# A change to a kernel

A Trainium2 kernel in Tile. Each change is traced through the code before it is run; then its result is given, and at the end why.

## The inputs

From the reference program:

~~~python
D_MODEL = 1024
BATCH = 1
SEQ = 4096
DEPTH = 1
D_MIX = D_MODEL
D_ATTN = D_MIX // 2
D_POOL = D_MIX - D_ATTN
HEAD_DIM = 64
N_Q_HEADS = D_ATTN // HEAD_DIM
N_KV_HEADS = 2
Q_PER_KV = N_Q_HEADS // N_KV_HEADS
D_KV = N_KV_HEADS * HEAD_DIM
WINDOW = 128
BLOCK = 128
N_BUCKETS = 32
MAX_DISTANCE = 128
POOL_WINDOWS = (2, 4, 8, 16)
N_POOL_GROUPS = len(POOL_WINDOWS)
POOL_GROUP = D_POOL // N_POOL_GROUPS
D_IN = 2 * D_ATTN + 2 * D_KV + 2 * D_POOL
EPS = 1e-6
NEG = -1e30
kernel_name = "hymba_bidir_swa_pool_hybrid"
_drawn_inputs = setup_inputs
def setup_inputs(seed: int = 0) -> dict:
    key = jax.random.key(seed)
    ks = jax.random.split(key, 10)
    f32 = jnp.float32
    x = jax.random.normal(ks[0], (BATCH, SEQ, D_MODEL), f32)
    pre_norm_g = 1.0 + 0.05 * jax.random.normal(ks[1], (DEPTH, D_MODEL), f32)
    w_in = jax.random.normal(ks[2], (DEPTH, D_MODEL, D_IN), f32) * D_MODEL ** -0.5
    rel_bias = 0.5 * jax.random.normal(ks[3], (N_BUCKETS, N_Q_HEADS), f32)
    attn_sink = 0.5 * jax.random.normal(ks[4], (DEPTH, N_Q_HEADS), f32)
    pool_w = jax.random.normal(ks[5], (DEPTH, N_POOL_GROUPS, POOL_GROUP, POOL_GROUP), f32) * POOL_GROUP ** -0.5
    pool_scale = 1.0 + 0.1 * jax.random.normal(ks[6], (DEPTH, D_POOL), f32)
    w_out = jax.random.normal(ks[7], (DEPTH, D_MIX, D_MODEL), f32) * D_MIX ** -0.5
    post_norm_g = 1.0 + 0.05 * jax.random.normal(ks[8], (DEPTH, D_MODEL), f32)
    return {"x": x, "pre_norm_g": pre_norm_g, "w_in": w_in, "rel_bias": rel_bias,
            "attn_sink": attn_sink, "pool_w": pool_w, "pool_scale": pool_scale,
            "w_out": w_out, "post_norm_g": post_norm_g}
def setup_inputs(seed=0):
    import zlib
    import numpy as np
    out = dict(_drawn_inputs(seed))
    spreads = {}
    factors = {'attn_sink': 8.0}
    for name, (base, spread) in spreads.items():
        noise = np.random.default_rng([zlib.crc32(name.encode()), seed]).standard_normal(out[name].shape)
        drawn = base * np.exp(spread * noise) if base else spread * noise
        out[name] = __import__('jax').numpy.asarray(drawn.astype(out[name].dtype))
    for name, factor in factors.items():
        out[name] = (out[name] * factor).astype(out[name].dtype)
    return out
~~~

## The kernel

This version passes the check below. Parts that the changes do not touch are left out, as marked.

~~~python
from contextlib import ExitStack
import numpy as np
import concourse.bass as bass
import concourse.tile as tile
from concourse import mybir
from concourse._compat import with_exitstack
F32 = mybir.dt.float32
F16 = mybir.dt.float16
BF16 = mybir.dt.bfloat16
I32 = mybir.dt.int32
AF = mybir.ActivationFunctionType
ALU = mybir.AluOpType
PSUM = bass.MemoryType.PSUM
DRAM = bass.MemoryType.DRAM
P = 128
# ... lines 16 to 18 left out
T = 512
NM = S // T
# ... lines 21 to 44 left out
class Steps:
# ... lines 46 to 67 left out
    def run(self):
# ... lines 69 to 77 left out
        free = dict.fromkeys(("PE", "DVE", "ACT", "POOL", "SP", "NET"), 0.0)
# ... lines 79 to 109 left out
        self.begun, self.end = begun, max(free.values())
        for n in sorted(range(n_steps), key=lambda n: (begun[n], n)):
            _, _, _, fn, args, _, _ = self.steps[n]
            fn(*args)
@with_exitstack
def hybrid_layer(ctx: ExitStack, tc, io, out):
    nc = tc.nc
    ctx.enter_context(nc.allow_low_precision("float16 pairs that carry a float32"))
    const = ctx.enter_context(tc.tile_pool(name="const", bufs=1))
    comm = ctx.enter_context(tc.tile_pool(name="comm", bufs=2))
    dram = ctx.enter_context(tc.tile_pool(name="dram", bufs=1, space=DRAM))
    gemm = ctx.enter_context(tc.tile_pool(name="gemm", bufs=1, space=PSUM))
    XB0 = const.tile([P, 8192], F16, name="xb0")
    XT0 = const.tile([P, 8192], F16, name="xt0")
    XB1 = const.tile([P, 8192], F16, name="xb1")
    NT = const.tile([P, 3 * D], F32, name="nt")
    g_pre = const.tile([P, KT], F32, name="g_pre")
    ones16 = const.tile([P, P], BF16, name="ones16")
    mhalf = const.tile([P, 1], F32, name="mhalf")
    wb_h = XB0[:, : 6 * D].rearrange("p (a k c) -> p a k c", a=6, k=KT)
    wb_l = XT0[:, : 6 * D].rearrange("p (a k c) -> p a k c", a=6, k=KT)
    bias = NT.rearrange("p (h k) -> p h k", h=NH)
    sw = const.tile([P, 18], F32, name="sw")
    sc = const.tile([P, 18], F32, name="sc")
    isc = const.tile([P, 18], F32, name="isc")
    cg = const.tile([P, 8], F32, name="cg")
    uf = const.tile([P, 1], F32, name="uf")
    gaf = const.tile([P, 1], F32, name="gaf")
    gs = const.tile([P, 1], F32, name="gs")
    gh = const.tile([P, 1], F32, name="gh")
    gsc = const.tile([P, KT], F32, name="gsc")
    cg0 = const.tile([P, 4], F32, name="cg0")
    com = const.tile([P, 1], F32, name="com")
    rat = const.tile([P, 2], F32, name="rat")
    invc = const.tile([P, NH], F32, name="invc")
    negc = const.tile([P, NH], F32, name="negc")
    nsink = const.tile([P, NH], F32, name="nsink")
    rowsc = const.tile([P, KT], F32, name="rowsc")
    sigma = const.tile([P, 1], F32, name="sigma")
    epss = const.tile([P, 1], F32, name="epss")
    psc = const.tile([P, 4], F32, name="psc")
    rs_scr = dram.tile([NM, T], F32, name="rs_scr")
    f_row = dram.tile([NH, 512], F32, name="f_row")
    f_scr = dram.tile([NH, FR + 1, NF], F32, name="f_scr")
    x_scr = dram.tile([NU, P, 2, 2, HK, UT], F16, name="x_scr")
    yp_scr = dram.tile([NB, P, 4, P], F32, name="yp_scr")
    ga_scr = dram.tile([NB, P, 4, P], F32, name="ga_scr")
    wb_scr = dram.tile([6, P, 2, D], F16, name="wb_scr")
    w_scr = dram.tile([8, P, 2, HK, 512], F16, name="w_scr")
    def scale_pow(dst, n2, floor, top):
        m2 = comm.tile([P, 1], F32, name="m2", tag="m2")
        nc.vector.tensor_reduce(out=m2, in_=n2, axis=mybir.AxisListType.XY, op=ALU.max)
        scale_of(dst, m2, floor, top)
    def scale_of(dst, m2, floor, top):
        m3 = comm.tile([P, 1], F32, name="m3", tag="m3")
        nc.vector.tensor_scalar(
            out=m3, in0=m2, scalar1=floor, scalar2=2.0 / (top * top), op0=ALU.max, op1=ALU.mult
        )
        m4 = comm.tile([P, 1], F32, name="m4", tag="m4")
        nc.vector.tensor_scalar(
            out=m4.bitcast(I32), in0=m3.bitcast(I32), scalar1=24, scalar2=127,
            op0=ALU.logical_shift_right, op1=ALU.bitwise_xor,
        )
        nc.vector.tensor_scalar(
            out=m4.bitcast(I32), in0=m4.bitcast(I32), scalar1=23, scalar2=None,
            op0=ALU.logical_shift_left,
        )
        src = m4 if dst.shape[-1] == 1 else m4.to_broadcast(list(dst.shape))
        nc.vector.tensor_scalar(out=dst, in0=src, scalar1=2.0**63, scalar2=None, op0=ALU.mult)
    with ExitStack() as actx:
        pa = actx.enter_context(tc.tile_pool(name="pa", bufs=1))
        psa = actx.enter_context(tc.tile_pool(name="psa", bufs=1, space=PSUM))
        GP, UU, GA = range(3)
        XT1 = pa.tile([P, 8192], F16, name="xt1")
        RAW = pa.tile([P, 4, D], F32, name="raw")
        wq = pa.tile([P, 21, 2, 2, HK, P], F16, name="wq")
        ubuf = pa.tile([P, 4, T + 24], F32, name="ubuf")
        sg = pa.tile([P, 4, T + 8], F32, name="sg")
        ident = pa.tile([P, P], F32, name="ident")
        onesf = pa.tile([P, P], F32, name="onesf")
# ... lines 190 to 195 stand in the diff
        yt = [pa.tile([P, T + 24], F32, name=f"yt{i}") for i in range(2)]
        ws = pa.tile([P, T + 24], F32, name="ws")
        pw = ws[:, :T].rearrange("p (j c) -> p j c", j=4)
        turns = dict.fromkeys(("sq", "n2", "wup"), 0)
        def turn(name):
            turns[name] += 1
            return turns[name] % 2
        def operand(tile):
            return tile.rearrange("p (u b v k t) -> p u b v k t", u=2, b=2, v=2, k=HK)
        def flat32(tile):
            return tile.bitcast(F32)
        xb = [operand(XB0), operand(XB1)]
        xt = [t.rearrange("p (o v k t) -> p o v k t", o=4, v=2, k=HK) for t in (XT0, XT1)]
        A11, A12, A21, A22, S1, S2, S3, S4 = range(8)
        slot = {}
        for q, places in ((GP, (4, 5, 6, 7, 6, 3, 20, 2)), (UU, (12, 13, 14, 15, 14, 11, 0, 10)),
                          (GA, (16, 17, 18, 19, 18, 8, 1, 9))):
            for op, i in enumerate(places):
                slot[q, op] = i
        wq32 = wq.bitcast(F32).rearrange("p n v s k c -> p n (v s k c)").rearrange(
            "p n (s c) -> p n s c", s=2
        )
        raws = {GP: wq32[:, 0:4], UU: wq32[:, 8:12],
                GA: RAW.rearrange("p n (s c) -> p n s c", s=2)}
        def raw_keys(q, i):
            if q == GA:
                return [f"RAW{i}"]
            i += 8 * (q == UU)
            return [f"w{i}h", f"w{i}l"]
        def tile_keys(q, si):
            a = si // 2
            return [f"tile{q}.{si}"] + raw_keys(q, 2 * a) + raw_keys(q, 2 * a + 1)
        def quarter_keys(q, i):
            return [f"tile{q}.{2 * (i // 2)}", f"tile{q}.{2 * (i // 2) + 1}"] + raw_keys(q, i)
        T1, T3, T2, T4 = range(4)
        M0, SL = 19.0, 2.65
        M1 = M0 + SL * 24 + 12.0
        EV = 25.0
        def start(m):
            return M1 + SL * 21 * (m - 1)
        st = Steps()
        do = st.add
        def dve(n):
            return 0.1 + n * 0.0012
        def act(n):
            return 0.2 + n * 0.00088
        def pool(n):
            return 0.15 + n * 0.0023
        def ld(key, dst, src, mb, r=(), w=()):
            do("SP", 0.45, key, nc.sync.dma_start, dst, src, r=r, w=w, dma=mb / 0.3)
        def t_scalar(eng, out, in0, s1, op0, s2=None, op1=None):
            if op1 is None:
                eng.tensor_scalar(out=out, in0=in0, scalar1=s1, scalar2=None, op0=op0)
            else:
                eng.tensor_scalar(out=out, in0=in0, scalar1=s1, scalar2=s2, op0=op0, op1=op1)
        V, G, A = nc.vector, nc.gpsimd, nc.scalar
        def tt(eng, out, in0, in1, op):
            eng.tensor_tensor(out=out, in0=in0, in1=in1, op=op)
        def stt(out, in0, scalar, in1, op0, op1):
            V.scalar_tensor_tensor(out=out, in0=in0, scalar=scalar, in1=in1, op0=op0, op1=op1)
        def first_use():
            A.activation(pa.tile([P, 1], F32, name="dummya"), mhalf, AF.Silu)
        def square(m, i, src):
            A.activation(src, src, AF.Square, scale=X_SQ, accum_out=ssq[m % 2][:, i : i + 1])
        def root(m, cs):
            s = ssq[m % 2][:, cs]
            t_scalar(G, s, s, EPS, ALU.add)
            tt(G, rs4[:, cs], s, mhalf.to_broadcast(list(s.shape)), ALU.pow)
        do("DVE", 0.3, -9, lambda: V.memset(mhalf, -0.5), w=["mhalf"])
        do("DVE", 0.3, -9, lambda: V.memset(ones16, 1.0), w=["ones"])
        do("POOL", 0.3, -9, lambda: G.memset(onesf, 1.0), w=["onesf"])
        do("ACT", 1.6, -9, first_use, r=["mhalf"])
        x_blk = [io["x"][b * P : (b + 1) * P, :] for b in range(NB)]
        xT = io["xT"].rearrange("(b k p) (m t) -> k p b m t", b=2, p=P, t=T)
        def w_src(si):
            return io["w_a"][si]
        def w_load(q, i, key):
            dst = raws[q][:, 2 * (i // 2) : 2 * (i // 2) + 2, i % 2]
            src = w_src((A_GP if q == GP else A_GA) + i).rearrange("p (k g) c -> p k (g c)", k=2)
            ld(key, dst, src, 0.5, w=[f"tile{q}.{i}"])
        row_t = {}
        def row_load():
            row_t["b"] = pa.tile([32, NH], F32, name="rbias")
            nc.sync.dma_start(row_t["b"], io["rel_bias"])
            row_t["o"] = yt[0][:32, :T]
            nc.sync.dma_start(row_t["o"], io["onehot"])
        def row_prod():
            row_t["p"] = psa.tile([NH, 512], F32, name="fp", tag="n20")
            nc.tensor.matmul(row_t["p"], row_t["b"], row_t["o"], start=True, stop=True)
        def row_keep():
            row_t["s"] = row_t["o"][:NH]
            A.copy(row_t["s"], row_t["p"])
        def row_store():
            nc.sync.dma_start(f_row, row_t["s"])
        do("SP", 0.9, -4.5, row_load, w=["row", "yt0"], dma=0.3)
        n0 = flat32(XB1).rearrange("p (k u b t) -> p k u b t", k=HK, u=2, b=2)
        bc = {}
        def tok(u):
            return slice(u * UT, u * UT + UT)
        for u in range(2):
            for c in range(HK):
                ld(-9 + 5.5 * u + 0.1 * c, n0[:, c, u], io["x0"][u, c], 0.25, w=[f"n0.{c}.{u}"])
            if u == 0:
                ld(-8.65, g_pre, io["g_pre"], 0.02, w=["gpre"])
                ld(-8.64, ident, io["ident"], 0.06, w=["ident"])
            for i in range(2):
                w_load(GP, 2 * u + i, -8 + 4 * u)
        def spread_tile(n, tag):
            return psa.tile([P, n], F32, name=f"sp{n}", tag=f"wup{tag}")
        def gain_most():
            g2 = comm.tile([P, KT], F32, name="g2", tag="g2")
            m2 = comm.tile([P, 1], F32, name="m2", tag="m2")
            tt(V, g2, g_pre, g_pre, ALU.mult)
            V.tensor_reduce(out=m2, in_=g2, axis=mybir.AxisListType.X, op=ALU.max)
            bc["m"] = m2
        def gain_spread():
            bc["g"] = spread_tile(P, 0)
            nc.tensor.matmul(bc["g"], bc["m"].to_broadcast([P, P]), ident, start=True, stop=True)
        def gain_scale():
            m2 = comm.tile([P, 1], F32, name="m2", tag="m2")
            V.tensor_reduce(out=m2, in_=bc.pop("g"), axis=mybir.AxisListType.X, op=ALU.max)
            scale_of(gs, m2, 1e-30, H_SCALE)
            t_scalar(V, gsc, g_pre, gs, ALU.mult)
            t_scalar(V, gh, gs, 1.0 / H_SCALE, ALU.mult)
        do("DVE", 0.5, -6, gain_most, r=["gpre"], w=["gmost"])
        def turn_over(n):
            t = psa.tile([P, 2, 2 * P], F32, name=f"idle{n}", tag="v")
            for _ in range(n):
                nc.tensor.matmul(t[:, 0, :P], ones16, ones16, start=True, stop=True,
                                 skip_group_check=True)
        do("PE", 5.5, -9, turn_over, 52, r=["ones"], w=["bankv", "turned"])
        do("PE", 0.3, -6, gain_spread, r=["ident", "gmost", "turned"], w=["bc", "spread0"])
        do("PE", 2.3, -6, turn_over, 40, r=["ones", "spread0"], w=["bankv"])
        do("DVE", 1.4, -6, gain_scale, r=["gpre"], w=["gs", "bc"])
        xsq = NT[:, : 2 * D].rearrange("p (k b t) -> p k b t", k=HK, b=2)
        def first_square(c):
            A.activation(xsq[:, c], n0[:, c, 0], AF.Square, scale=X_SQ)
        def first_add(c, d):
            tt(V, xsq[:, d], xsq[:, d], xsq[:, c], ALU.add)
        def first_fold():
            tt(V, xsq[:, 3, 0], xsq[:, 3, 0], xsq[:, 3, 1], ALU.add)
        def first_sum():
            bc["s"] = spread_tile(2, 1)
            for i in range(2):
                nc.tensor.matmul(
                    bc["s"][:, i : i + 1], xsq[:, 3, 0, i * P : (i + 1) * P], onesf[:, 0:1],
                    start=(i == 0), stop=True, skip_group_check=True,
                )
        def first_eps():
            t_scalar(V, ssq[0][:, 0:2], bc.pop("s"), EPS, ALU.add)
        def first_root(cs):
            tt(G, rs4[:, cs], ssq[0][:, cs], mhalf.to_broadcast([P, 2]), ALU.pow)
        def bc_new():
            bc[0] = psa.tile([P, T], F32, name="bc0", tag="wup0")
        def spread(m, i):
            nc.tensor.matmul(
                bc[m][:, i * P : (i + 1) * P], rs4[:, i : i + 1].to_broadcast([P, P]), ident,
                start=True, stop=True, skip_group_check=True,
            )
        def spread_all(m):
# ... lines 356 to 363 stand in the diff
                rows, rs_scr[m].rearrange("(o t) -> o t", o=1).to_broadcast([P, T])
            )
        def n_view(m, c):
            return NT[:, (c % 2) * D : (c % 2 + 1) * D].rearrange("p (b t) -> p b t", b=2)
        def norm(m, c, b):
            n = n_view(m, c)[:, b]
            k = HK * b + c
            stt(n, n, gsc[:, k : k + 1], bc[m], ALU.mult, ALU.mult)
        def norm_half(c, u):
            for b in range(2):
                n, k = n0[:, c, u, b], HK * b + c
                stt(n, n, gsc[:, k : k + 1], bc[0][:, tok(u)], ALU.mult, ALU.mult)
        def b_out(m, c, v, u=None):
            x = xb[m % 2][:, :, :, v, c, :]
            return x.rearrange("p u b t -> p b u t") if u is None else x[:, u]
        def b_in(m, c, u=None):
            if u is not None:
                return n0[:, c, u]
            return n_view(m, c).rearrange("p b (u t) -> p b u t", u=2)
        LOW0 = ((), ())
        def b_high(m, c, u=None):
            A.copy(b_out(m, c, 0, u), b_in(m, c, u))
        def b_low(m, c, u=None):
            tt(G if u is not None and c in LOW0[u] else V, b_out(m, c, 1, u), b_in(m, c, u), b_out(m, c, 0, u), ALU.subtract)
        ts = NT[:, 2 * D : 3 * D].rearrange("p (o t) -> p o t", o=4)
        def t_sums(m, c, eng):
            n = b_in(m, c)
            tt(eng, ts[:, 0:2], n[:, :, 1], n[:, 0], ALU.subtract)
            tt(eng, ts[:, 2], n[:, 1, 1], ts[:, 0], ALU.subtract)
            tt(eng, ts[:, 3], n[:, 1, 0], ts[:, 2], ALU.subtract)
        def t_out(m, c, v):
            return xt[m % 2][:, :, v, c, :]
        def t_high(m, c):
            A.copy(t_out(m, c, 0), ts)
        def t_low(m, c):
            tt(V, t_out(m, c, 1), ts, t_out(m, c, 0), ALU.subtract)
        do("POOL", 0.01, -4, bc_new, w=["bc"])
        for c in range(HK):
            do("ACT", act(512), -5 + 0.1 * c, first_square, c,
               r=[f"n0.{c}.0"], w=[f"xsq{c}"])
        for c, d in ((0, 1), (2, 3), (1, 3)):
            do("DVE", dve(512), -4, first_add, c, d, r=[f"xsq{c}"], w=[f"xsq{d}"])
        do("DVE", dve(256), -4, first_fold, w=["xsq3"])
        do("PE", 0.5, -4, first_sum, r=["onesf", "xsq3"], w=["wup1", "summed"])
        do("DVE", 0.2, -4, first_eps, w=["wup1", "ssq0"])
        do("POOL", 0.8, -3, first_root, slice(0, 2), r=["mhalf", "ssq0"], w=["rs0"])
        for i, t, k in ((2, xn1, "xn"), (3, NT[:, 2 * D : 3 * D], "ts")):
            ld(-2.5 + 0.1 * i, t, x_blk[i], 0.5, w=[k])
            do("ACT", 1.3, 14 + 0.1 * i, square, 0, i, t, w=[k, f"ssq0.{i}"])
        do("POOL", 1.0, -3, root, 0, slice(2, 4), r=["mhalf", "ssq0.2", "ssq0.3"], w=["rs1"])
        for u in range(2):
            for i in (2 * u, 2 * u + 1):
                do("PE", 0.3, -3, spread, 0, i, r=["ident", f"rs{u}", "bc"], w=[f"bc{i}"])
            k = (9.4, 19.5)[u]
            for c in range(HK):
                do("DVE", 0.85, k + 0.5 * c, norm_half, c, u,
                   r=["gs"] + [f"bc{i}" for i in (2 * u, 2 * u + 1)],
                   w=[f"n0.{c}.{u}"])
                do("ACT", act(512), k + 0.5 * c + 0.1, b_high, 0, c, u, r=[f"n0.{c}.{u}"],
                   w=[f"xb0.{c}.{u}h"])
                e, us = ("POOL", 1.4) if c in LOW0[u] else ("DVE", dve(512))
                do(e, us, k + 0.5 * c + 0.2, b_low, 0, c, u,
                   r=[f"n0.{c}.{u}", f"xb0.{c}.{u}h"], w=[f"xb0.{c}.{u}l"])
        for i in range(4):
            w_load(GA, i, 10 + 0.1 * i)
        n0s = [f"n0.{c}.{h}" for c in range(HK) for h in range(2)]
        def x_operands(m, c, key, eng):
            b = m % 2
            n = f"n{0 if m == 0 else 1}.{c if m == 0 else c % 2}"
            more = n0s if m == 1 else []
            if m:
                do("ACT", act(D), key, b_high, m, c, r=[n], w=[f"xb{b}.{c}h"] + more)
                do("DVE", dve(D), key + 0.5, b_low, m, c, r=[n, f"xb{b}.{c}h"], w=[f"xb{b}.{c}l"])
            e = G if eng == "POOL" else V
            us = pool(512) + 2 * pool(256) if eng == "POOL" else dve(512) + 2 * dve(256)
            do(eng, us, key, t_sums, m, c, e, r=[n], w=["ts"])
            do("ACT", act(D), key + 0.2, t_high, m, c, r=["ts"], w=[f"xt{b}.{c}h"])
            do("DVE", dve(D), key + 0.5, t_low, m, c, r=["ts", f"xt{b}.{c}h"], w=[f"xt{b}.{c}l"])
        n2_t = {}
        def w_square(raw, z):
# ... lines 444 to 489 left out
        def sum_weights(q, scale, group, key, step, eng, again=False):
# ... lines 491 to 514 left out
        for i, op, key in ((0, A11, 9.5), (1, A12, 12.5)):
# ... lines 516 to 530 left out
        for i, op, key in ((2, A21, 16.0), (3, A22, 17.0)):
# ... lines 532 to 574 left out
        cc = [pa.tile([P, 2, 2 * P], F32, name=f"cc{i}") for i in range(5)]
# ... lines 576 to 582 left out
        def plain(q, base):
            ops = {(0, 0): A11, (0, 1): A12, (1, 0): A21, (1, 1): A22}
            for n, (a, h) in enumerate(((0, 0), (1, 0), (0, 1), (1, 1))):
# ... lines 586 to 604 left out
                else:
# ... lines 606 to 609 left out
                    do("SP", 0.9, t + 1.0, ga_out, 0, a, h, cc[i], r=[f"cc{i}"], dma=0.9)
# ... lines 611 to 613 left out
        def quad(m, q, g):
# ... lines 615 to 646 left out
            def after(slot, c, ck, a, h):
# ... lines 648 to 651 left out
                else:
                    do("ACT", act(512) + 0.1, base + SL * slot + 1.0 - EV,
                       lambda: silu(c, c, a, GA), r=extra[q], w=[ck])
                    do("SP", 0.9, base + SL * slot + 2.0, ga_out, m, a, h, c, r=[ck], dma=0.9)
# ... lines 656 to 676 left out
            else:
# ... lines 678 to 680 left out
                do("SP", 0.9, base + SL * 9 + 1.0, ga_out, m, 1, 0, c, r=[ck], dma=0.9)
# ... lines 682 to 699 left out
            if m == NM - 1:
                e = cur[:, o + T : o + T + 8]
                tt(V, e, e, edge[:, j, 8:16], ALU.mult)
            stt(t[:, :K], cur[:, o : o + K], 1.0 / w, u[:, 8 : 8 + K], ALU.mult, ALU.subtract)
        def span_k(m):
            return (8 if m == 0 else 0), T + 8 * (m == NM - 1)
        def pool_gate(m, j):
            a, b = span_k(m)
            t = yt[j % 2][:, a:b]
            tt(G, t, t, sg[:, j, a:b], ALU.mult)
        def pool_store(m, j):
            t, b = yt[j % 2], m * BPM
            if m:
                nc.sync.dma_start(yp_scr[b - 1, :, j, P - 8 :], t[:, 0:8])
            nc.sync.dma_start(
                yp_scr[b : b + 3, :, j, :].rearrange("b p t -> p b t"),
                t[:, 8 : 8 + 3 * P].rearrange("p (b t) -> p b t", b=3),
            )
            n = P if m == NM - 1 else P - 8
            nc.sync.dma_start(yp_scr[b + 3, :, j, :n], t[:, 8 + 3 * P : 8 + 3 * P + n])
        def pooling(m, key):
            for j in range(4):
                a = j // 2
                yk = f"yt{j % 2}"
                do("DVE", (j + 2) * 0.73, key + 2.5 * j, pool_tile, m, j,
                   r=[f"u{a}0", f"u{a}1", "edge", "uh"], w=[yk, "ws"])
                do("POOL", pool(T), key + 2.5 * j + 2, pool_gate, m, j,
                   r=[f"sg{a}0", f"sg{a}1", "sh"], w=[yk])
                do("SP", 1.6, key + 2.5 * j + 4, pool_store, m, j, r=[yk], dma=0.9)
            if m < NM - 1:
                do("DVE", 0.2, key + 11, lambda: V.tensor_copy(ubuf[:, :, :16], ubuf[:, :, T : T + 16]),
                   r=[f"u{a}{h}" for a in range(2) for h in range(2)], w=["uh"])
                do("DVE", 0.2, key + 13, lambda: V.tensor_copy(sg[:, :, :8], sg[:, :, T : T + 8]),
                   r=[f"sg{a}{h}" for a in range(2) for h in range(2)], w=["sh"])
        for u in range(2):
            do("SP", 0.45, 60 + u, lambda u=u: nc.sync.dma_start(x_scr[u], xb[0][:, u]),
               r=[f"xb0.{c}.{h}{v}" for c in range(HK) for h in range(2) for v in "hl"], dma=3.5)
        norms(range(24, 28), 28, [tile_view(GA, i) for i in range(4)],
              [tile_keys(GA, i) for i in range(4)], "a4", slice(4, 8))
        def ga_flags():
            w_gates(cg[:, 4:8], slice(4, 8))
            t_scalar(V, gaf, sc[:, 4:5], GA_EVAC * H_SCALE, ALU.mult)
        do("DVE", 0.4, 46, ga_flags, r=["swa4"], w=["swga4"])
        plain_weights(GA, (sw[:, 4:5],) * 2, ("a4",) * 2, (32, 34, 40, 42))
        ld(9, pw, io["pool_w"].rearrange("j p c -> p j c"), 0.25, w=["ws"])
        wut = flat32(XT0).rearrange("p (j c) -> p j c", j=4)
        def u_prod(j, half):
            pp = n2_t["up", j, half] = psa.tile(
                [P, 4, P], F32, name=f"wup{j}_{half}", tag=f"wup{half}"
            )
            for k in range(4):
                kk = half * 4 + k
                nc.tensor.matmul(
                    pp[:, k], wut[:, j, kk * P : (kk + 1) * P], pw[:, j], start=True, stop=True
                )
        def u_square(j, half, z):
            A.activation(
                sqt[z][:, half * 512 : half * 512 + 512].rearrange("p (k c) -> p k c", k=4),
                n2_t["up", j, half], AF.Square,
            )
        def u_keep(j, half):
            dst = raws[UU][:, 2 * (j // 2) + half, j % 2].rearrange("p (k c) -> p k c", k=4)
            A.copy(dst, n2_t["up", j, half])
        bcs = [f"bc{i}" for i in range(4)]
        U0 = 36.0
        b = turn("n2")
        for j in range(4):
            ld(9.5 + 0.1 * j, wut[:, j], io["w_uT"][j], 0.5, w=[f"wut{j}"])
            z = turn("sq")
            for half in range(2):
                t = U0 + 4 * j + 2 * half
                do("PE", 1.0, t, u_prod, j, half, r=["ws", f"wut{j}"], w=[f"wup{half}"] + bcs)
                do("ACT", act(512), t + 1.2, u_square, j, half, z, r=[f"wup{half}"], w=[f"sqt{z}"])
                do("ACT", act(512), t + 1.2, u_keep, j, half, r=[f"wup{half}"],
                   w=[f"tile{UU}.{j}{half}"])
            do("PE", 0.5, U0 + 4 * j + 5, w_norm, z, "u4", j, 4, b, r=["ones", f"sqt{z}"],
               w=[f"n2{b}"])
        for j in range(4):
            do("DVE", 0.01, U0, lambda: None, r=[f"tile{UU}.{j}{half}" for half in range(2)],
               w=[f"tile{UU}.{j}"])
# ... lines 780 to 785 stand in the diff
        ld(40, edge.rearrange("p a b -> p (a b)"),
           io["edge"].rearrange("(o a) -> o a", o=1).to_broadcast([P, 64]), 0.05, w=["edge"])
        plain(GA, M0 + SL * 8 + 2)
        plain(UU, M0 + SL * 16 + 8)
        sum_weights(GP, com, "gc", M1 - 16, 3.0, "DVE", True)
        sum_weights(UU, sw[:, 8:9], "u4", M1 + 8, 3.0, "DVE")
        sum_weights(GA, sw[:, 4:5], "a4", M1 + 27, 3.0, "DVE")
# ... lines 793 to 799 stand in the diff
                t = key - 9 - early + 3 * i if m > 1 else 20 + i
                ld(t - 3, xn, x_blk[BPM * m + i], 0.5, w=[k])
                do("ACT", 1.3, t, square, m, i, xn, w=[k, f"ssq{m % 2}.{i}"])
            do("POOL", 1.0, key + 3 - early, root, m, slice(0, 4), r=[f"ssq{m % 2}.{i}" for i in range(4)] + ["mhalf"],
               w=["rs4", "rs0", "rs1"])
            if m < MS:
                spread_key = f"wup{m % 2}"
# ... lines 807 to 816 stand in the diff
                ld(k - 9, n_view(m, c), xT[c][:, :, m], 0.5,
                   w=[n] + ([f"xsq{i}" for i in range(HK)] if m == 1 and c < 2 else []))
                for h in range(2):
                    do("DVE", dve(512), k + h, norm, m, c, h, r=["gs", spread_key], w=[n])
                x_operands(m, c, k + 2, "DVE")
            if m < NM - 1:
                for u in range(2):
                    do("SP", 0.45, key + 55 + 4 * u,
                       lambda u=u: nc.sync.dma_start(x_scr[2 * m + u], xb[b][:, u]),
                       r=xkeys(m, "b"), dma=3.5)
        total = pa.tile([P, KT], F32, name="total")
        def total_square(z, src, j, scale=1.0):
            A.activation(sqt[z], src, AF.Square, scale=scale, accum_out=total[:, j : j + 1])
        def total_norm(name, cols, b):
            n2_t[name] = psa.tile([P, cols.stop - cols.start], F32, name=f"tn{name}", tag=f"n2{b}")
            nc.tensor.matmul(n2_t[name], onesf, total[:, cols], start=True, stop=True)
        def total_scale(name, cols):
            scale_of(sw[:, cols], n2_t.pop(name), 1e-20, W_SCALE)
            t_scalar(V, sc[:, cols], sw[:, cols], gh, ALU.mult)
            V.reciprocal(isc[:, cols], sc[:, cols])
        def wb_steps(j, key):
            s = 2 * (j % 2)
            raw, stage = RAW[:, s], RAW[:, s + 1].bitcast(F16).rearrange("p (v c) -> p v c", v=2)
            rk, sk = f"RAW{s}", f"RAW{s + 1}"
            si = SB + j
            ld(key - 6, raw, io["w_b"][j].rearrange("p k c -> p (k c)"), 0.5, w=[rk])
            if j == B_V:
                norms([key], key + 2, [raw], [[rk]], f"b{j}", slice(si, si + 1))
            else:
                z, b = turn("sq"), turn("n2")
                do("ACT", act(D) + 0.2, key, total_square, z, raw, j, r=[rk], w=[f"sqt{z}", f"tot{j}"])
                do("PE", 0.1, key + 0.5, total_norm, j, slice(j, j + 1), b, r=["onesf", f"tot{j}"],
                   w=[f"n2{b}"])
                do("DVE", 1.3, key + 2, total_scale, j, slice(si, si + 1), r=["gs"],
                   w=[f"n2{b}", f"swb{j}"])
            do("ACT", act(D), key + 4,
               lambda: A.activation(stage[:, 0], raw, AF.Copy, scale=sw[:, si : si + 1]),
               r=[rk, f"swb{j}"], w=[sk])
            do("DVE", dve(D), key + 6,
               lambda: stt(stage[:, 1], raw, sw[:, si : si + 1], stage[:, 0], ALU.mult,
                           ALU.subtract),
               r=[rk, f"swb{j}"], w=[sk])
            do("SP", 0.45, key + 8, lambda: nc.sync.dma_start(wb_scr[j], stage), r=[sk],
               w=[f"wbs{j}"], dma=1.8)
        def bias_rows():
            nc.sync.dma_start(
                f_scr,
                f_row.rearrange("h (o f) -> h o f", o=1).to_broadcast([NH, FR + 1, NF]),
            )
        def row_steps(key):
            do("SP", 0.45, key, row_store, r=["yt0"], w=["frow"], dma=0.1)
            do("SP", 0.45, key + 10, bias_rows, r=["frow"], w=["fscr"], dma=4.0)
        def bias_load():
            f0 = f_scr[0:1, 0, :]
            for p0 in range(0, P, FR):
                nc.sync.dma_start(
                    bias[p0 : p0 + FR],
                    bass.AP(
                        tensor=f0.tensor, offset=f0.offset + P - 1 - p0,
                        ap=[[NF - 1, FR], [(FR + 1) * NF, NH], [1, 3 * P]],
                    ),
                )
        def mask_load():
            row_t["m"] = sqt[0].bitcast(F32)[:, : 3 * P]
            nc.sync.dma_start(row_t["m"], io["mask"])
        def sink_load():
            row_t["sk"] = pa.tile([P, NH], F32, name="sk")
            nc.sync.dma_start(
                row_t["sk"], io["sink"].rearrange("(o a) -> o a", o=1).to_broadcast([P, NH])
            )
            nc.sync.dma_start(psc, io["pool_scale"])
        def bias_scales():
            t_scalar(V, nsink, row_t["sk"], -1.0, ALU.mult)
            for h in range(NH):
                q = SB + B_Q + h % 4
                hs, qs, ks = slice(h, h + 1), slice(q, q + 1), slice(SB + B_K, SB + B_K + 1)
                tt(V, invc[:, hs], sc[:, qs], sc[:, ks], ALU.mult)
                tt(V, negc[:, hs], isc[:, qs], isc[:, ks], ALU.mult)
            t_scalar(V, invc, invc, 2.0**-5, ALU.mult)
            t_scalar(V, negc, negc, -(2.0**5), ALU.mult)
        def bias_head(h):
            stt(bias[:, h], bias[:, h], invc[:, h : h + 1], row_t["m"], ALU.mult, ALU.add)
        def bias_steps(key):
            do("SP", 1.8, key, bias_load, r=["fscr"], w=["n1.0", "n1.1", "ts"], dma=5.0)
            do("SP", 0.45, key + 1, mask_load, w=["mask", "sqt0"], dma=0.6)
# ... lines 902 to 917 left out
        def out_steps(key):
            do("SP", 0.9, key - 10, sink_load, w=["sinks"], dma=0.2)
# ... lines 920 to 945 left out
        def wo_keep(k, i, o, key, n):
# ... lines 947 to 950 left out
            do("SP", 1.8, key + 2, wo_store, k, o, stage, r=sk, dma=1.8)
# ... lines 952 to 975 left out
        for m in range(1, NM):
# ... lines 977 to 992 left out
            if m == NM - 2:
                lasts = xkeys(m, "b") + xkeys(m, "t")
                for j in range(6):
                    do("SP", 0.9, start(NM - 1) + 10 + 2 * j, wb_load, j, r=[f"wbs{j}"], w=lasts,
# ... lines 997 to 999 left out
        with tc.manual_schedule(engines={E.PE, E.DVE, E.Activation, E.Pool, E.SP}):
# ... lines 1001 to 1443 left out
    V, G = nc.vector, nc.gpsimd
# ... lines 1445 to 1693 left out
    with tc.manual_schedule(engines={E.PE, E.DVE, E.Activation, E.Pool, E.SP}):
# ... lines 1695 to 1725 left out
    key = np.arange(3 * P)[None, :] - P - np.arange(P)[:, None]
# ... lines 1727 to 1759 left out
~~~

## The check

Each version is built for the chip and then run in the instruction-level simulator with its race detector on. The run must end, and the outputs must be finite and agree with the reference within bounds. A version can fail by a data race, a semaphore race, a deadlock, NaN or inf, wrong values, a read of memory that it has not written, or a refusal by the build. The simulator fills memory that was never written with NaN and refuses most reads of bytes that still belong to an earlier tile. Tile gives a tile its slot at its first write; tiles of one tag take their slots in the order in which the code first writes them, while other ready work may be reordered; a deadlock over slots is found when the kernel is built.

## Change 1, to the kernel above

~~~diff
--- before.py
+++ after.py
@@ -190,6 +190,7 @@
         edge = pa.tile([P, 4, 16], F32, name="edge")
         rs4 = pa.tile([P, 4], F32, name="rs4")
         rows = pa.tile([P, T], F32, name="rows")
+        turned = [pa.tile([P, 32], F32, name=f"turned{i}") for i in range(2)]
         xn1 = pa.tile([P, D], F32, name="xn")
         sqt = [pa.tile([P, D], BF16, name=f"sq{i}") for i in range(2)]
         ssq = [pa.tile([P, 4], F32, name=f"ssq{i}") for i in range(2)]
@@ -356,8 +357,15 @@
             bc[m] = psa.tile([P, T], F32, name=f"bc{m}", tag=f"wup{m % 2}")
             for i in range(4):
                 spread(m, i)
+        def rows_turn(m):
+            V.tensor_copy(turned[0][:, :4], rs4)
+            V.transpose(out=turned[1], in_=turned[0])
         def rows_store(m):
-            nc.sync.dma_start(rs_scr[m].rearrange("(i p) -> p i", i=4), rs4)
+            for i in range(4):
+                nc.sync.dma_start(
+                    rs_scr[m, i * P : (i + 1) * P].rearrange("(r c) -> r c", c=32),
+                    turned[1][i::32, :],
+                )
         def rows_load(m):
             bc[m] = rows
             nc.sync.dma_start(
@@ -780,6 +788,7 @@
         do("DVE", 1.5, U0 + 18, w_scale, "u4", slice(8, 12), r=["gs"], w=[f"n2{b}", "swu4", "u4"])
         plain_weights(UU, (sw[:, 8:9],) * 2, ("u4",) * 2, (52, 54, 60, 62))
         def pads():
+            V.memset(turned[0], 0.0)
             V.memset(ubuf[:, :, 0:16], 0.0)
             V.memset(ubuf[:, :, T + 16 : T + 24], 0.0)
         do("DVE", 0.3, 30, pads, w=["uh", "u00", "u01", "u10", "u11"])
@@ -793,7 +802,7 @@
         MS = 3
         def prepare(m):
             key = start(m) - 55
-            early = 16 * (m >= MS)
+            early = 20 * (m >= MS)
             b = m % 2
             for i in range(4):
                 xn, k = (xn1, "xn") if m > 1 or i % 2 == 0 else (NT[:, 2 * D : 3 * D], "ts")
@@ -807,10 +816,11 @@
                 do("PE", 1.2, key + 5, spread_all, m, r=["rs4", "ident"], w=[spread_key])
             else:
                 spread_key = "rsp"
-                do("SP", 0.6, key - 12, rows_store, m, r=["rs4"], w=["rs_scr"])
+                do("DVE", 0.5, key - 12, rows_turn, m, r=["rs4"], w=["turned"])
+                do("SP", 1.8, key - 12, rows_store, m, r=["turned"], w=["rs_scr"])
                 do("NET", 12.0, key - 12, lambda: None, w=["rs_scr"])
                 do("SP", 0.45, key - 8, rows_load, m, r=["rs_scr"], w=["rsp"])
-                do("NET", 7.0, key - 8, lambda: None, w=["rsp"])
+                do("NET", 8.0, key - 8, lambda: None, w=["rsp"])
             for c in range(HK):
                 k = key + 14 + 9 * c
                 n = f"n1.{c % 2}"
~~~

### Trace

1. The hunks in order.
- Hunk 1: `turned = [pa.tile([P, 32], F32, ...) for i in range(2)]`, two SBUF tiles in pool `pa` (bufs=1) with distinct names, 128 bytes per partition each.
- Hunk 2: new `rows_turn(m)`, a DVE copy of `rs4` into `turned[0][:, :4]` and a DVE transpose into `turned[1]`. `rows_store` becomes four SP DMAs from `turned[1][i::32, :]` into quarters of `rs_scr[m]`.
- Hunk 3: `pads` also does `V.memset(turned[0], 0.0)`.
- Hunk 4: `early` goes from 16 to 20 for m >= 3.
- Hunk 5: a DVE step is inserted with key name "turned", the store step reads "turned" in place of "rs4", and NET goes from 7 to 8. No PSUM bank or tag is touched.

2. Space. The large tiles nearly fill SBUF, so the bytes are added, taking D = 1024 and HK = 4 (which fit the printed 8192-element views).
- const: XB0, XT0 and XB1 are 3 × 16384, and NT is 12288, giving 61440.
- pa: XT1 16384, RAW 16384, wq 21·2·2·4·128·2 = 86016, ubuf 8576, sg 8320, ident and onesf 1024, edge 256, rows 2048, xn 4096, sqt 4096, yt 4288, ws 2144, cc 10240. The sum is 163872.
- Together these are 225312. Printed small tiles, each rounded to 32 bytes, add 1120 in const, 256 in comm (two buffers) and 224 in pa, giving 226912.
- The change adds 256, giving 227168. The active size is 224 KiB = 229376, which leaves 2208.
The Trainium skill's SBUF page gives about 208 KiB usable after the descriptor scratch, 212992 bytes. The version before already exceeds that and passes its build, so the scratch cannot be reserved in full here. Tiles in left-out lines cannot be counted. The printed sum has room for 256 bytes; a small risk stays open.

3. Index arithmetic of the transpose. `spread` takes column `rs4[:, i : i + 1]` for tokens `i * P : (i + 1) * P`, so rs4[p, i] belongs to token 128i + p. The old store, "(i p) -> p i", agrees. The Trainium skill's VectorE page says the DVE transposes independent 32×32 blocks. A [128, 32] input has four blocks down the partitions and one across. Thus turned1[32r + a, c] = turned0[32r + c, a], and for a = i < 4 this is rs4[32r + c, i].

4. Does the store put those values back in place? For i = 0, `turned[1][0::32, :]` takes partitions 0, 32, 64, 96; for i = 1 it takes 1, 33, 65, 97; for i = 3 it takes 3, 35, 67, 99. Each source is [4, 32]. The destination `rs_scr[m, i*P:(i+1)*P]` viewed "(r c) -> r c" with c=32 is also [4, 32], at DRAM index 128i + 32r + c. The value is rs4[32r + c, i], token 128i + 32r + c. Example: i = 2, r = 3, c = 5 reads partition 98, column 5, which is rs4[101, 2], and writes index 357 = 256 + 101. The four writes are disjoint and cover 0..511. Values are right.

5. Legality of the partition step of 32. The rule that dim 0 must step exactly one row concerns compute engines. The DMA rule is that the partition comes from dim 0 alone and later dims stay in the row. Here dim 0 steps 32 partitions with count 4 and dim 1 steps one element. The operand is SBUF-side on SP, and no dim after the first steps partitions. The DVE operands are plain: copy [P, 4] to [P, 4], transpose [P, 32] to [P, 32], all F32 in SBUF, starting at partition 0 and divisible by 32 both ways. The skill states no dtype limit for the DVE transpose; the two-byte limit belongs to the DMA X-bar. The builder's own check of a 4-byte transpose is not printed.

6. Does the transpose read unwritten bytes? Columns 4..31 of `turned[0]` are written only by the memset in `pads`, whose step has w=["uh", "u00", ...] and not "turned". No key orders it before `rows_turn`. The steps are called in order of `begun`. M1 = 19 + 63.6 + 12 = 94.6, start(3) = 94.6 + 111.3 = 205.9, key = 150.9, so the first `rows_turn` has priority 138.9. It also needs rs4 of m = 3, whose root has priority 150.9 + 3 − 20 = 133.9 behind four squares from 121.9 on. `pads` has priority 30, and the writes of ubuf by `plain(UU, M0 + SL*16 + 8)` at about 69 and the pooling follow it through the u keys. The scheduler body is left out, but both steps are on DVE and the lag is about 100 units. So the memset precedes. The later copies touch only columns 0..3, so the zeros stay for m = 4..7. Closed, by priority rather than by a key.

7. Could the memset clobber a live copy? Only if `pads` came after a `rows_turn`, which step 6 excludes. It runs once.

8. Same-engine chain: memset, copy, transpose on DVE. The skill warns that the DRAIN does not make a same-engine read-after-write safe. These are tile accesses on `pa` tiles, and Tile tracks RAW and WAR and emits the waits; `manual_schedule` fixes issue order. The printed code already relies on this, for example in `scale_of` (m3, then m4 twice), with no hand-written wait. The new accesses are of the same kind.

9. Reuse of `turned[1]`, `rs4` and `rs_scr`. Step order for m: root writes "rs4", `rows_turn` reads it and writes "turned", `rows_store` reads "turned", and NET and `rows_load` follow on "rs_scr". For m + 1 the root is 55.65 later and follows the reader of "rs4"; the next `rows_turn` writes "turned" after the store. At run time Tile holds the transpose until the four DMAs have read `turned[1]`. The load of row m reads all four quarters, so it waits on four DMAs; the queue does not order its read after their writes, but Tile's waits on the DRAM tile cover each. Rows differ per m in `rs_scr`.

10. Does the name "turned" collide? `turn_over` at −9 has w=["bankv", "turned"] and `gain_spread` reads it. A late write of that key only waits on steps that ended long before, so no cycle arises. The Python name differs from `turns`, `turn` and `turn_over`.

11. The shift of `early`. For m = 3 the square priorities go from 125.9 to 121.9 and the root from 137.9 to 133.9. The root and spread of m = 2 sit at 98.25 and 100.25, so rs4 is free. ssq[1] was last read by the root of m = 1. `xn1` stays under key "xn", written and squared in turn. `rows` for m + 1 loads at key(m) + 55.65 − 8 = +47.65, after the last norm of m at +14 + 27 + 1 = +42, and "rsp" guards it in any case. The NET steps call nothing.

12. Weighing. No certain fault was found. The riskiest new access is the full-width transpose read of `turned[0]`, closed by the memset in `pads` at priority 30 against 138.9. Next come uncounted left-out tiles and the builder's acceptance of the stepped slice and fp32 transpose. The forecast is a pass.

Verdict before the run: it passes the check (chance of passing: 86 in 100).

### Result

The version passed the check. It also gave the right result on a Trainium2 chip.

## Why change 1 passed

A near version read memory that it had not written, or went out of bounds:

~~~text
RuntimeError: Attempt to read data for sbuf tensor turned0_116 (id: 42) accessed memory that's partially uninitialized
~~~

From that version to this one:

~~~diff
--- before.py
+++ after.py
@@ -789,4 +789,5 @@
         plain_weights(UU, (sw[:, 8:9],) * 2, ("u4",) * 2, (52, 54, 60, 62))
         def pads():
+            V.memset(turned[0], 0.0)
             V.memset(ubuf[:, :, 0:16], 0.0)
             V.memset(ubuf[:, :, T + 16 : T + 24], 0.0)
~~~

`rows_turn` copies `rs4` only into `turned[0][:, :4]`, but `V.transpose(out=turned[1], in_=turned[0])` reads all 32 columns. The message of the near version, "partially uninitialized" on `turned0_116`, fits exactly that: columns 4 to 31 had no writer. The transpose as the reader is the likely pair, since the message names only the tensor and no other printed line reads `turned[0]`. The one added line, `V.memset(turned[0], 0.0)` in `pads`, writes the whole tile. The `pads` step has priority 30, against 138.9 for the first `rows_turn`, and later copies leave columns 4 to 31 alone, so one memset serves every m.

The rule, that a VectorE read of unwritten SBUF bytes is refused, comes from the check and the message. The missing values would not have reached `rs_scr`: row i of each transposed block, for i below 4, comes from column i of the source, and `turned[1][i::32, :]` selects only those rows.

The other place that could break is the index order. By the 32×32 block rule of the Trainium skill's VectorE page, partition 32r + i, column c, holds `rs4[32r + c, i]`. It is stored at 128i + 32r + c, where `rows_load` expects that token. The simulator and chip runs both agree.

The trace in hindsight. The forecast was right. Step 6 decided it: it found that columns 4 to 31 have no writer but the memset, and set priority 30 against 138.9, recounted from M1 = 94.6, start(3) = 205.9 and key = 150.9. Steps 3 and 4 closed the layout. Step 6 rested partly on the left-out body of the scheduler, which orders by begin time, and step 2 could not count tiles in left-out lines; its printed sum of 227168 bytes recounts. The result settles the doubts about space, the fp32 transpose and the slice that steps 32 partitions, all of which were accepted.

To carry over. When a small result is copied into part of a tile so that a 32×32 VectorE transpose can take the full block, check that the remaining columns have been written before the first transpose, even if no later line uses their transposed values.
